# Bidirectional delta-rule and gated linear attention blocks with feed-forward layers

A Trainium2 kernel in Tile, and a series of changes to it. Each change is traced through the code, then its result is given.

The first section runs a delta-rule layer for eight head groups. Python generators are advanced round by round: `stream` issues the dense projections, `side` jobs evacuate and convolve them, `prep` inverts triangular blocks, `seq` carries the state through six chunks in both directions, and `onorm` normalises and gates the result into `oD`. Dense products split each operand into a high and a low F32R part and accumulate three products in PSUM, while the scalar and vector engines evacuate PSUM and the Pool engine shares the elementwise work. Later sections apply a feed-forward layer, a gated linear attention layer and a second feed-forward layer to the resident `xT` tiles. Tile orders engines by tracked tile accesses; pool tags with a fixed `bufs` limit how many tiles of a kind are live.

## The inputs

The reference program's inputs, by name, type and shape:

~~~text
x: float32 [1, 512, 1024]
c: float32 [1, 1024]
ctx: float32 [1, 256, 1024]
c_ctx: float32 [1024]
ada_w: float32 [2, 1024, 6144]
ada_b: float32 [2, 6144]
norm_mix_g: float32 [2, 1024]
norm_ffn_g: float32 [2, 1024]
ffn_w1: float32 [2, 1024, 4096]
ffn_w2: float32 [2, 4096, 1024]
dn_w_in: float32 [1, 1024, 6208]
dn_conv_w: float32 [1, 4096, 5]
dn_a_log: float32 [1, 2, 16]
dn_dt_bias: float32 [1, 2, 16]
dn_norm_g: float32 [1, 128]
dn_w_out: float32 [1, 2048, 1024]
gla_w_in: float32 [1, 1024, 3104]
gla_gate_w2: float32 [1, 2, 16, 512]
gla_gate_b2: float32 [1, 2, 512]
gla_norm_g: float32 [1, 256]
gla_w_out: float32 [1, 1024, 1024]
attn_w_in: float32 [0, 1024, 1536]
attn_q_norm_g: float32 [0, 128]
attn_k_norm_g: float32 [0, 128]
attn_w_out: float32 [0, 1024, 1024]
~~~

## The kernel

This version passes the check below. Parts that the changes do not touch are left out, as marked.

~~~python
import math
from contextlib import ExitStack
import numpy as np
import concourse.bass as bass
import concourse.tile as tile
from concourse import mybir
F32 = mybir.dt.float32
F32R = mybir.dt.float32r
U32 = mybir.dt.uint32
AF = mybir.ActivationFunctionType
ALU = mybir.AluOpType
PSUM = bass.MemoryType.PSUM
P = 128
NT = 768
NCTX = 256
NX = 512
NCH = 6
NG = 770
NPE = 32
EPS = 1e-6
SPL_ALL = ((0, 256), (256, 512))
SPL_X = ((256, 512),)
G_2I = 0
G_LVL = 1
NGC = 8
def cg(c):
    return c * P + (2 if c >= 2 else 0)
# ... lines 28 to 50 left out
class Dev:
    def __init__(self, tc, I, O):
        self.tc, self.nc, self.I, self.O = tc, tc.nc, I, O
        self.dve = tc.nc.vector
        self.act = tc.nc.scalar
        self.pool = tc.nc.gpsimd
        self.pe = tc.nc.tensor
        self.n = 0
    def nm(self, s):
        self.n += 1
        return f"{s}{self.n}"
    def tt(self, o, a, b, op, eng=None):
        (eng or self.dve).tensor_tensor(o, a, b, op=op)
    def stt(self, o, a, s, b, op0, op1):
        self.dve.scalar_tensor_tensor(o, a, s, b, op0=op0, op1=op1)
    def dump(self, name, ap):
        if name in self.O:
            self.nc.sync.dma_start(self.O[name], ap)
def body(tc, I, O):
    D = Dev(tc, I, O)
    nc, dve, act, pool, pe, nm, tt, stt = D.nc, D.dve, D.act, D.pool, D.pe, D.nm, D.tt, D.stt
    MUL, ADD, SUB, MAX, MIN = ALU.mult, ALU.add, ALU.subtract, ALU.max, ALU.min
    with ExitStack() as top:
        cp = top.enter_context(tc.tile_pool(reuse_waits="tile", name="cp", bufs=1))
        wpools = [top.enter_context(tc.tile_pool(reuse_waits="tile", name="wp", bufs=3))]
        hxp = top.enter_context(tc.tile_pool(reuse_waits="tile", name="hxp", bufs=8))
        psd = top.enter_context(tc.tile_pool(reuse_waits="tile", name="psd", bufs=2, space=PSUM))
        PS = dict(w=0, xb=0)
        drp = top.enter_context(tc.tile_pool(reuse_waits="tile", name="drp", bufs=1, space=bass.MemoryType.DRAM))
        def mm(out, lhsT, rhs, start=True, stop=True):
            pe.matmul(out, lhsT, rhs, start=start, stop=stop, skip_group_check=True)
        def ps512():
            return psd.tile([P, 512], F32, name=nm("d512"), tag="d512")
        def ps256():
            if PS["pair"] is None:
                return PS["c"].tile([P, 256], F32, name=nm("d256"), tag="d256", bufs=2)
            if not PS["pair"]:
                t = PS["c"].tile([P, 2, 256], F32, name=nm("d256"), tag="d256", bufs=1)
                PS["pair"] = [t[:, 1], t[:, 0]]
            return PS["pair"].pop()
        def psm(tag="c"):
            if PS["nc"] == 4 and PS["pair"] is None:
                tag = "c"
            return PS["c"].tile([P, 512], F32, name=nm(tag), tag=tag, bufs={"c": PS["nc"], "n": 1, "s": 2}[tag])
        def ps_scope(es, pair, nc_=4):
            PS["nc"] = nc_
            PS["c"] = es.enter_context(tc.tile_pool(reuse_waits="tile", name=nm("psc"), bufs=4, space=PSUM))
            PS["pair"] = [] if pair else None
        small = cp.tile([P, 160], F32, name="small")
# ... lines 100 to 105 left out
        ones = cp.tile([P, P], F32, name="ones")
        dve.memset(ones, 1.0)
        identR = cp.tile([P, P], F32R, name="identR")
        ident = identR.bitcast(F32)
        ecol = cp.tile([P, 4], F32, name="ecol")
# ... lines 111 to 115 left out
        sc = cp.tile([P, 8, 32], F32, name="sc")
        dve.memset(sc, 0.0)
        th = cp.tile([P, 8, 2], F32, name="cth")
# ... lines 119 to 121 left out
        mods = cp.tile([P, 2, 6, 8, 2], F32, name="mods")
        apend = []
        def ada_flush():
            while apend:
                l, part, m, ps, row = apend.pop()
                mm(ps[:, P:P + 2], row, ccol[:, 3:5])
                tt(mods[:, l, part, m, :], ps[:, P:P + 2], adab[:, l, part * 8 + m:part * 8 + m + 1].broadcast_to([P, 2]), ADD)
        def ada(l, part, m, tag="n"):
            ada_flush()
            ps = psm(tag)
            for hf in range(2):
                r = wpools[-1].tile([P, 4, P], F32, name=nm("aw"), tag="wr")
# ... lines 134 to 143 left out
        def ada_some(n, tag="n"):
            for _ in range(min(n, len(rest))):
                ada(0, *rest.pop(0), tag)
        def ada_vec(n, ap, adp, cB):
            for _ in range(min(n, len(vrest))):
# ... lines 149 to 151 left out
                for hf in range(2):
                    w = ap.tile([P, 512], F32, name=nm("avw"), tag="wr")
                    nc.sync.dma_start(w, row[:, hf * 512:hf * 512 + 512])
                    ws.append(w)
                for s in range(2):
                    p = adp.tile([P, 1024], F32, name=nm("avp"), tag="avp")
# ... lines 158 to 164 left out
        def weights(wd, hf, nb):
            wp = wpools[-1]
            r = wp.tile([P, 4, P], F32, name=nm("wr"), tag="wr")
            nc.sync.dma_start(r, wd[:, hf * 4:hf * 4 + 4])
            PS["w"] = (PS["w"] + 1) % (nb + PS["xb"])
            if PS["w"] >= nb:
                wp, nb = PS["xp"], PS["xb"]
            wh = wp.tile([P, 4, P], F32R, name=nm("wh"), tag="wh", bufs=nb)
            wl = wp.tile([P, 4, P], F32R, name=nm("wl"), tag="wl", bufs=nb)
            act.copy(wh, r)
            tt(wl, r, wh.bitcast(F32), SUB, dve if hf and PS["nc"] == 3 else pool)
            return wh, wl
        def dstep(outs, spl, wh, wl, k4, k, nk, xh, xl, shared=False):
            for (w, x) in ((wh, xh), (wh, xl), (wl, xh)):
                for (o, n), ps in zip(spl, outs):
                    first = k == 0 and w is wh and x is xh and not (shared and n == 256)
                    lst = k == nk - 1 and w is wl
                    mm(ps[:, :n], w[:, k4, :], x[:, o:o + n], start=first, stop=lst)
        def dense(wd, nk, rhs, spl, evac, last=None):
            outs = []
            for (o, n) in spl:
                outs.append(ps512() if n == 512 else ps256())
            for hf in range(nk // 4):
                wh, wl = weights(wd, hf, 2 * len(wpools))
                for k4 in range(4):
                    k = hf * 4 + k4
                    dstep(outs, spl, wh, wl, k4, k, nk, *rhs(k))
            evac(outs)
        def split(src_f32, hi, lo, eng=None):
            act.copy(hi, src_f32)
            tt(lo, src_f32, hi.bitcast(F32), SUB, eng or pool)
        def hx_tiles():
            a = [hxp.tile([P, NT], F32R, name=nm("hh"), tag="hh") for _ in range(8)]
            b = [hxp.tile([P, NT], F32R, name=nm("hl"), tag="hl") for _ in range(8)]
            return a, b
        def norm_mod(getx, sqsum, l, gi, p_shift, p_scale, spl, tp, inplace=False, pre=None, post=None):
            t0, t1 = spl[0][0], spl[-1][0] + spl[-1][1]
            rst = tp.tile([P, NT], F32, name=nm("rst"), tag="n3")
# ... lines 203 to 207 left out
            ac = tp.tile([P, 8, 2], F32, name=nm("ac"), tag="ac")
# ... lines 209 to 215 left out
            for kt in range(8):
# ... lines 217 to 220 left out
                t = getx(kt) if inplace else tp.tile([P, NT], F32, name=nm("nt"), tag="n3")
# ... lines 222 to 234 left out
        def sq_acc(acc, x, first, spl, tp, last=False):
            pieces = spl if last else ((spl[0][0], spl[-1][0] + spl[-1][1] - spl[0][0]),)
            if first:
                for (o, n) in pieces:
                    act.activation(acc[:, o:o + n], x[:, o:o + n], AF.Square)
            else:
                s = tp.tile([P, NT], F32, name=nm("sq"), tag="n3")
                for (o, n) in pieces:
                    act.activation(s[:, o:o + n], x[:, o:o + n], AF.Square)
                    tt(acc[:, o:o + n], acc[:, o:o + n], s[:, o:o + n], ADD)
        oD = drp.tile([16, P, NT], F32, name="oD")
        yD = drp.tile([8, P, NT], F32, name="yD")
        with ExitStack() as dn:
            ps_scope(dn, True, 2)
            dc = dn.enter_context(tc.tile_pool(reuse_waits="tile", name="dc", bufs=1))
            RA = dc.tile([P, NT], F32R, name="RA")
            biasE = dc.tile([P, NCH, 2, 16], F32, name="biasE")
            neG = dc.tile([P, NCH, 2, 16], F32, name="neG")
            tailb = dc.tile([P, NCH, 2, 16], F32, name="tailb")
            eGl = dc.tile([P, NCH, 2, 16], F32, name="eGl")
            eG = dc.tile([P, NCH, 2, 16], F32, name="eG")
            with tc.tile_pool(reuse_waits="tile", name="x0", bufs=1) as x0p, tc.tile_pool(reuse_waits="tile", name="n3", bufs=3) as n3:
                sqs = x0p.tile([P, NT], F32, name="sqs0")
                xt0 = x0p.tile([P, 8, NT], F32, name="xt0")
# ... lines 259 to 261 left out
                with tc.tile_pool(reuse_waits="tile", name="wps", bufs=16) as wps:
# ... lines 263 to 265 left out
                    def pre(kt):
                        ada(0, 1, kt)
                        ada(0, 0, kt, "s")
                    def post(kt, hh, hl):
                        if kt == 0:
                            outs4.extend([(ps256(), ps512()), None])
                            outs4.extend([None, None])
                        if kt % 4 == 0:
                            for i in range(1):
                                w4[i] = weights(first4[i], kt // 4, 8)
                        for i in range(1):
                            dstep(outs4[i], SPL_ALL, *w4[i], kt % 4, kt, 8, hh, hl, i % 2 == 1)
                    rhs = norm_mod(lambda k: xt0[:, k], sqs, 0, 0, 0, 1, SPL_ALL, n3, True, pre, post)
                    wpools.pop()
            crt = wpools[0].tile([P, 4, P], F32, name="crt", tag="wr")
            nc.sync.dma_start(crt, I["cstr"])
            dve.tensor_copy(identR, crt[:, 0])
            cR = dc.tile([P, 3, P], F32R, name="cR")
            dve.tensor_copy(cR, crt[:, 1:4])
            mbR, selR = [cR[:, 0], cR[:, 1]], cR[:, 2]
            cm = dc.tile([P, 3, P], F32, name="cm")
            nc.sync.dma_start(cm, I["cst"])
            im1, mup, mlo = cm[:, 0], cm[:, 1], cm[:, 2]
            convw = dc.tile([P, 32, 5], F32, name="convw")
            nc.sync.dma_start(convw, I["convw"])
            dve.tensor_scalar(dng, dng, 0.5, None, op0=MUL)
            with tc.tile_pool(reuse_waits="tile", name="gt", bufs=1) as gt:
                scm = gt.tile([P, 2, NT], F32, name="scm")
                nc.sync.dma_start(scm, I["scm"])
                lend = gt.tile([P, 2, P], F32, name="lend")
                nc.sync.dma_start(lend, I["lend"])
                l127, l0 = lend[:, 0], lend[:, 1]
                coef = gt.tile([P, 1], F32, name="coef")
                act.activation(coef, gcol[:, 1:2], AF.Exp)
                dve.tensor_scalar(coef, coef, -1.0, None, op0=MUL)
                z = gt.tile([P, NT], F32, name="gz")
                e = gt.tile([P, NT], F32, name="ge")
                GB = gt.tile([P, NT], F32, name="GB")
                def ev(outs):
                    for (o, n), ps in zip(SPL_ALL, outs):
                        dve.tensor_scalar(z[:, o:o + n], ps[:, :n], gcol[:, 0:1], ccol[:, 2:3], op0=ADD, op1=MUL)
# ... lines 307 to 317 left out
                colT = gt.tile([P, NCH, P], F32, name="colT")
# ... lines 319 to 336 left out
            hd1 = dn.enter_context(tc.tile_pool(reuse_waits="tile", name="hd1", bufs=1))
            t4p = dn.enter_context(tc.tile_pool(reuse_waits="tile", name="t4p", bufs=3))
            sp = dn.enter_context(tc.tile_pool(reuse_waits="tile", name="sp", bufs=3))
            t2p = dn.enter_context(tc.tile_pool(reuse_waits="tile", name="t2p", bufs=1))
            hd2 = dn.enter_context(tc.tile_pool(reuse_waits="tile", name="hd2", bufs=2))
            cv3 = dn.enter_context(tc.tile_pool(reuse_waits="tile", name="cv3", bufs=4))
            rps = []
            for i in range(1):
                t = dc.tile([P, 774], F32, name=f"rp{i}")
# ... lines 346 to 348 left out
            LC = dc.tile([P, 2, 12, 64], F32, name="LC")
# ... lines 350 to 352 left out
            ready = {}
            def pmm(out, lhsT, rhs, start=True, stop=True):
                pin(pe.matmul(out, lhsT, rhs, start=start, stop=stop, skip_group_check=True))
            def idle(n):
                for _ in range(n):
                    yield
            def nat(src, dst_ap, scale=None):
                for c0, cn in ((0, 4), (4, 2)):
                    ps = psm("n")
# ... lines 362 to 370 left out
            def conv(ft, outs, bite, done):
# ... lines 372 to 375 left out
                cv = cv3.tile([P, NG], F32, name=nm("cv"), tag="c3")
# ... lines 377 to 379 left out
                for n, tap in enumerate((0, 1, 3, 4)):
                    stt(cv, rp[:, tap:tap + NG], w[:, tap:tap + 1], cv, MUL, ADD)
                    if n % bite == bite - 1:
                        yield
                t = cv3.tile([P, NG], F32, name=nm("tn"), tag="c3")
                act.activation(t, cv, AF.Tanh, scale=0.5)
                yield
                yield from done(cv, t)
            def norms(g, n):
                W, dst = ready[g, "W"]
                act.activation(W[:, 0:n], W[:, 0:n], AF.Ln)
                sk = sp.tile([P, NCH], F32, name=nm("sk"), tag="sk", bufs=3)
                act.activation(sk, W[:, 0:6], AF.Exp, scale=0.5)
                act.activation(W[:, 0:n], W[:, 0:n], AF.Exp, scale=-0.5)
                rk2 = sp.tile([P, NCH], F32, name=nm("rk"), tag="rk", bufs=3)
                tb = sp.tile([P, NCH, 2, 2], F32, name=nm("tb"), tag="tb", bufs=3)
                tt(rk2, W[:, 0:6], W[:, 0:6], MUL)
                tt(tb, tailb[:, :, :, 2 * g:2 * g + 2],
                   rk2.unsqueeze(2).unsqueeze(3).broadcast_to([P, NCH, 2, 2]), MUL)
                ready[g, "KT"] = (dst, rk2, sk, tb)
            def kq_done(g, kind):
                def done(cv, t):
                    while state["seqdone"] < g - 2:
                        yield
                    dst = hd2.tile([P, NG], F32, name=nm(kind), tag=kind)
                    stt(dst, t, 1.0, cv, ADD, MUL)
                    yield
                    sq = cv
                    act.activation(sq, dst, AF.Square)
                    yield from idle(2)
                    ps = psm("n")
                    for c in range(NCH):
                        o = cg(c)
                        pmm(ps[:, 2 * c:2 * c + 2], sq[:, o:o + P], ones[:, 0:2])
                    ss = ps[:, 0:2 * NCH].rearrange("p (c t) -> p c t", t=2)[:, :, 0]
                    if kind == "KT":
                        W = sp.tile([P, 18], F32, name=nm("W"), tag="W", bufs=2)
                        dve.tensor_scalar(W[:, 0:6], ss, 4 * EPS, None, op0=ADD)
                        ready[g, "W"] = (W, dst)
                        if g < 2:
                            norms(g, 6)
                    else:
                        wq = sp.tile([P, NCH], F32, name=nm("wq"), tag="wq", bufs=3)
                        dve.tensor_scalar(wq, ss, 4 * EPS, 512 * EPS, op0=ADD, op1=MUL)
                        ready[g, "QT"] = (dst, wq)
                    yield
                return done
            def v_done(g, hh):
                def done(cv, t):
                    stt(t, t, 1.0, cv, ADD, MUL)
                    yield
                    yield
                    while (g, "KT") not in ready:
                        yield
                    if hh == 0:
                        ready[g, "Vn"] = hd2.tile([P, NCH, 2, P], F32, name=nm("Vn"), tag="Vn")
                    yield from nat(t, ready[g, "Vn"][:, :, hh, :], ready[g, "KT"][2])
                    ready[g, "V", hh] = True
                return done
            def zev(g, hh, outs):
                while g > 0 and (g - 1, "of", hh) not in ready:
                    yield
                sz = cv3.tile([P, NT], F32, name=nm("sz"), tag="sz", bufs=2)
                for (o, n), ps in zip(SPL_ALL, outs):
                    act.activation(sz[:, o:o + n], ps[:, :n], AF.Tanh, scale=0.5)
                    stt(sz[:, o:o + n], sz[:, o:o + n], 1.0, ps[:, :n], ADD, MUL)
                ready[g, "sz", hh] = sz
                state["evac"] += 1
                yield
            def adag():
                while rest:
                    part, m = rest.pop(0)
                    ps = psm("n")
                    for hf in range(2):
                        r = wpools[-1].tile([P, 4, P], F32, name=nm("aw"), tag="wr")
# ... lines 455 to 458 left out
                    row = sp.tile([P, P], F32, name=nm("arow"), tag="arow", bufs=1)
# ... lines 460 to 465 left out
            def prep(g, xb):
                Es_, As = [], []
                N = hd1.tile([P, NCH, 2, P], F32, name=nm("N"), tag="N")
                n = 2 * P
                def dec(c0, E, hd):
                    d, hh = hd // 2, hd % 2
                    r = 32 * d + 2 * g + hh
                    ps = psm()
                    pmm(ps[:, :n], selR[:, r:r + 1].broadcast_to([P, P]), RA[:, c0 * P:c0 * P + n], stop=False)
                    pmm(ps[:, :n], identR, mbR[d].unsqueeze(1).broadcast_to([P, 2, P]), start=False)
                    for c in range(2):
                        act.activation(E[:, hd, c, :], ps[:, c * P:(c + 1) * P], AF.Exp,
                                       bias=biasE[:, c0 + c, d, 2 * g + hh:2 * g + hh + 1])
                for c0 in (0, 2, 4):
                    E = t4p.tile([P, 4, 2, P], F32, name=nm("E"), tag="t4")
# ... lines 481 to 487 left out
                    QT = ready[g, "QT"][0]
                    Es = t2p.tile([P, 2, 2, P], F32, name=nm("Es"), tag="t2")
# ... lines 490 to 496 left out
                    KK = sp.tile([P, 2, P], F32, name=nm("KK"), tag="KK", bufs=2)
                    tt(KK, pv[:, 0], im1.unsqueeze(1).broadcast_to([P, 2, P]), MUL)
                    A = hd1.tile([P, 2, 4, P], F32, name=nm("A"), tag="A", bufs=6)
# ... lines 500 to 505 left out
                NdC = t4p.tile([P, 32, 32], F32, name=nm("NdC"), tag="t4")
# ... lines 507 to 515 left out
                Y = hd2.tile([P, 12, P], F32, name=nm("Y"), tag="N")
# ... lines 517 to 522 left out
                X = t4p.tile([P, 32, 32], F32, name=nm("X"), tag="t4")
                dve.transpose(X.rearrange("p i j -> p j i"), NdC.rearrange("p s j -> p j s"))
                yield
                for k in range(1, 31):
                    w = 31 - k
                    tmp = sp.tile([P, 256], F32, name=nm("tmp"), tag="KK", bufs=2)
# ... lines 529 to 538 left out
                Z1 = t4p.tile([P, 32, 32], F32, name=nm("Z1"), tag="t4")
                Z2 = t4p.tile([P, 32, 32], F32, name=nm("Z2"), tag="t4")
# ... lines 541 to 547 left out
                ZM = t4p.tile([P, 24, 32], F32, name=nm("ZM"), tag="t4")
# ... lines 549 to 552 left out
                def s32(ps):
                    return ps[:, 0:384].rearrange("p (s i) -> p s i", s=12)
                ps = psm()
                for p_ in range(12):
                    pmm(ps[:, p_ * 32:(p_ + 1) * 32], Y[:, p_], ZM[:, p_])
                    if p_ == 5:
                        yield
                for q in range(4):
                    act.copy(Y[qr[q], :, 32 * (q ^ 1):32 * (q ^ 1) + 32], s32(ps)[qr[q]])
                yield
                act.copy(LC[qr[0], :, :, 0:32], ZM[qr[0]].rearrange("p (t s) j -> p t s j", t=2))
                act.copy(LC[qr[3], :, :, 32:64], ZM[qr[3]].rearrange("p (t s) j -> p t s j", t=2))
                pb = psm()
                for p_ in range(12):
                    pmm(pb[:, p_ * 32:(p_ + 1) * 32], Y[:, p_], ZM[:, 12 + p_])
                    if p_ == 5:
                        act.copy(LC[qr[1], 0, :, 32:64], Z2[qr[1], fs[1]])
                        act.copy(LC[qr[1], 1, :, 32:64], Z2[qr[1], bs[1]])
                        act.copy(LC[qr[2], 0, :, 0:32], Z1[qr[2], bs[2]])
                        act.copy(LC[qr[2], 1, :, 0:32], Z1[qr[2], fs[2]])
                        yield
                sb = s32(pb)
                dve.transpose(LC[qr[1], 0, :, 0:32], sb[qr[0]])
                dve.transpose(LC[qr[2], 0, :, 32:64], sb[qr[3]])
                act.copy(LC[qr[1], 1, :, 0:32], sb[qr[1]])
                act.copy(LC[qr[2], 1, :, 32:64], sb[qr[2]])
                yield
                for q in range(4):
                    act.copy(Y[qr[q], :, 32 * (q ^ 1):32 * (q ^ 1) + 32], sb[qr[q]])
                for q in range(4):
                    tt(Y[qr[q], :, 32 * q:32 * q + 32], Z1[qr[q], fs[q]], Z2[qr[q], bs[q]], ADD)
                hf = [slice(0, 64), slice(64, 128)]
                for dst, t in ((Nf, 0), (Y, 1)):
                    pss = []
                    for b6 in range(2):
                        ps = psm()
                        for p_ in range(6):
                            pmm(ps[:, p_ * 64:(p_ + 1) * 64], Nf[:, 6 * b6 + p_], LC[:, t, 6 * b6 + p_])
                        pss.append(ps)
                        yield
                    for b6 in range(2):
                        pv = pss[b6][:, 0:384].rearrange("p (s i) -> p s i", s=6)
                        act.copy(dst[hf[0], 6 * b6:6 * b6 + 6, 64:128], pv[hf[0]])
                        act.copy(dst[hf[1], 6 * b6:6 * b6 + 6, 0:64], pv[hf[1]])
                    yield
                ready[g, "Y"] = (Y, As)
                state["prepped"] = g
            def kn_nat(g):
                Kn = hd1.tile([P, NCH, P], F32, name=nm("Kn"), tag="Kn")
                yield from nat(ready[g, "KT"][0], Kn)
                ready[g, "Kn"] = Kn
            def seq(g):
                KT, rk2, sk, tb = ready[g, "KT"]
                QT = ready[g, "QT"][0]
                Y, As = ready[g, "Y"]
                Vn, Kn = ready[g, "Vn"], ready[g, "Kn"]
                oN = hd1.tile([P, NCH, 2, P], F32, name=nm("oN"), tag="oN")
                ready[g, "oN"] = oN
                done = [False] * NCH
                S = [None, None]
                order = [list(range(6)), [1, 0, 5, 4, 3, 2]]
                r0 = 2 * g
                def h2(a_):
                    return a_.rearrange("p (h v) -> p h v", h=2)
                def pre(h):
# ... lines 618 to 621 left out
                    U = sp.tile([P, 2, P], F32, name=nm("U"), tag="U", bufs=2)
                    tt(U, Y[:, 2 * c:2 * c + 2], (mup if d == 0 else mlo).unsqueeze(1).broadcast_to([P, 2, P]), MUL, pool)
                    Kt = None
                    if step < 5:
                        Kt = sp.tile([P, 2, P], F32, name=nm("Kt"), tag="Kt", bufs=2)
# ... lines 627 to 629 left out
                def kx(h, p2, x, Kt):
                    step, d = divmod(h, 2)
                    c = order[d][step]
                    if step < 5:
                        for hh in range(2):
                            pmm(p2[:, hh * P:(hh + 1) * P], Kt[:, hh], x[:, hh])
                        Sn = sp.tile([P, 2 * P], F32, name=nm("S"), tag=f"S{d}", bufs=2)
                        if step == 0:
                            act.copy(Sn, p2[:, 0:256])
                        else:
                            for hh in range(2):
                                hs = slice(hh * P, (hh + 1) * P)
                                stt(Sn[:, hs], S[d][:, hs], eGl[:, c, d, r0 + hh:r0 + hh + 1], p2[:, hs], MUL, ADD)
                        S[d] = Sn
                    for hh in range(2):
                        pmm(p2[:, 256 + hh * P:256 + (hh + 1) * P], As[c // 2][:, c % 2, 2 * d + hh, :], x[:, hh])
                    if not done[c]:
                        done[c] = True
                        if step == 0:
                            act.copy(oN[:, c], h2(p2[:, 256:512]))
                            return
                    tt(oN[:, c], oN[:, c], h2(p2[:, 256:512]), ADD)
                nx = pre(0)
                prev = None
                for h in range(12):
                    step, d = divmod(h, 2)
                    c = order[d][step]
                    ks = slice(cg(c), cg(c) + P)
                    U, Kt = nx
                    if step == 0:
                        R = Vn[:, c]
                    else:
                        p1 = psm("s")
                        pmm(p1[:, 0:256], KT[:, ks], S[d])
                        R = sp.tile([P, 2, P], F32, name=nm("R"), tag="R", bufs=2)
                        for hh in range(2):
                            stt(R[:, hh], p1[:, hh * P:(hh + 1) * P], neG[:, c, d, r0 + hh:r0 + hh + 1], Vn[:, c, hh], MUL, ADD)
                        pmm(p1[:, 256:512], QT[:, ks], S[d])
                    if prev is not None:
                        kx(*prev)
                    if step > 0:
                        for hh in range(2):
                            pq = p1[:, 256 + hh * P:256 + (hh + 1) * P]
                            sg = eG[:, c, d, r0 + hh:r0 + hh + 1]
                            if not done[c]:
                                act.activation(oN[:, c, hh], pq, AF.Copy, scale=sg)
                            else:
                                stt(oN[:, c, hh], pq, sg, oN[:, c, hh], MUL, ADD)
                    if h == 11:
                        state["seqdone"] = g
                    yield
                    nx = pre(h + 1)
                    yield
                    p2 = psm("s")
                    for hh in range(2):
                        pmm(p2[:, hh * P:(hh + 1) * P], U[:, hh], R[:, hh])
                    x = sp.tile([P, 2, P], F32, name=nm("xv"), tag="xv", bufs=2)
                    act.copy(x, h2(p2[:, 0:256]))
                    prev = (h, p2, x, Kt)
                    yield
                kx(*prev)
                yield
            def onorm(g):
                oN = ready[g, "oN"]
                wq = ready[g, "QT"][1]
                yield
                if g < 6:
                    while (g + 2, "W") not in ready:
                        yield
                    ss = ready[g + 2, "W"][0][:, 6:18].rearrange("p (h c) -> p h c", h=2)
                else:
                    ss = sp.tile([P, 2, NCH], F32, name=nm("ss"), tag="ss", bufs=1)
                ts = []
                for hh in range(2):
                    sq = cv3.tile([P, NCH, P], F32, name=nm("osq"), tag="c3")
                    act.activation(sq, oN[:, :, hh, :], AF.Square)
                    ts.append(sq)
                yield
                for hh in range(2):
                    dve.tensor_reduce(ss[:, hh, :], ts[hh], axis=mybir.AxisListType.X, op=ADD)
                    stt(ss[:, hh], ss[:, hh], 1.0 / 128, wq, MUL, ADD)
                yield
                if g < 6:
                    norms(g + 2, 18)
                else:
                    act.activation(ss, ss, AF.Ln)
                    act.activation(ss, ss, AF.Exp, scale=-0.5)
                yield
                for hh in range(2):
                    tt(ts[hh], oN[:, :, hh, :], ss[:, hh, :].unsqueeze(2).broadcast_to([P, NCH, P]), MUL, dve if g > 6 else pool)
                yield
                ready[g, "on"] = True
                for hh in range(2):
                    while (g, "sz", hh) not in ready:
                        yield
                    sz = ready[g, "sz", hh]
                    f = cv3.tile([P, NT], F32, name=nm("of"), tag="c3")
                    for c0, cn in ((0, 4), (4, 2)):
                        yield
                        ps = psm("n")
                        for c in range(cn):
                            pin(pe.transpose(ps[:, c * P:(c + 1) * P], ts[hh][:, c0 + c, :], ident))
                        stt(f[:, c0 * P:(c0 + cn) * P], ps[:, :cn * P], dng, sz[:, c0 * P:(c0 + cn) * P], MUL, MUL)
                    nc.sync.dma_start(oD[2 * g + hh], f)
                    ready[g, "of", hh] = True
            side = []
            def wo_in():
                for k in range(8):
                    t = cv3.tile([P, NT], F32, name=nm("ol"), tag="c3")
                    nc.sync.dma_start(t, oD[k])
                    oh.append((hxp.tile([P, NT], F32R, name=nm("oh"), tag="hh"),
                               hxp.tile([P, NT], F32R, name=nm("olo"), tag="hl")))
                    split(t, *oh[k], dve if k % 2 else pool)
            def evy(mt, outs):
                t = cv3.tile([P, NT], F32, name=nm("yp"), tag="c3")
                for (o, n), ps in zip(SPL_ALL, outs):
                    act.copy(t[:, o:o + n], ps[:, :n])
                nc.sync.dma_start(yD[mt], t)
                state["evac"] += 1
                yield
            oh = []
            def job(kind, g, hh=0):
                if kind == "k":
                    return I["dn_qkv"][8 + g], rhs, lambda o: conv(8 + g, o, 2 if g < 1 else 1, kq_done(g, "KT"))
                if kind == "q":
                    return I["dn_qkv"][g], rhs, lambda o: conv(g, o, 2 if g < 1 else 1, kq_done(g, "QT"))
                if kind == "v":
                    return I["dn_qkv"][16 + 2 * g + hh], rhs, lambda o: conv(16 + 2 * g + hh, o, 1, v_done(g, hh))
                if kind == "z":
                    return I["dn_z"][2 * g + hh], rhs, lambda o: zev(g, hh, o)
                return I["dn_wo"][g, 0], lambda k: oh[k], lambda o: evy(g, o)
            plan = [[job("k", 0), job("q", 0), job("v", 0, 0), job("v", 0, 1), job("k", 1), job("q", 1)]]
            for g in range(6):
                plan.append([job("v", g + 1, 0), job("v", g + 1, 1), job("k", g + 2), job("q", g + 2), job("z", g, 0), job("z", g, 1)])
            plan.append([job("v", 7, 0), job("v", 7, 1)] + [job("z", g, hh) for g in (6, 7) for hh in range(2)])
            plan.append([job("w", mt) for mt in range(8)])
            def stream():
                jobs = [j for p in plan for j in p]
                nw = weights(jobs[0][0], 0, 2)
                for n, (wd, rh, fin) in enumerate(jobs):
                    while state["evac"] < n:
                        yield False
                    outs = [ps256(), ps512()]
                    for hf in range(2):
# ... lines 774 to 778 left out
                        for k4 in range(4):
                            k = hf * 4 + k4
                            xh, xl = rh(k)
                            for (w, x) in ((wh, xh), (wh, xl), (wl, xh)):
                                for (o, nn), ps in zip(SPL_ALL, outs):
                                    pmm(ps[:, :nn], w[:, k4, :], x[:, o:o + nn], start=k == 0 and w is wh and x is xh,
                                        stop=k == 7 and w is wl)
                            if k == 7:
                                side.insert(0, fin(outs))
                            yield True
            def advance():
                for s_ in list(side):
                    try:
                        next(s_)
                    except StopIteration:
                        side.remove(s_)
# ... lines 795 to 802 left out
            for g in range(-1, 8):
# ... lines 804 to 806 left out
                while True:
                    if g >= 0 and sq_ is None and state["prepped"] >= g and (g, "V", 0) in ready and (g, "V", 1) in ready and (g, "Kn") in ready:
                        sq_ = seq(g)
                    if sq_ is not None and sq_ != 1:
                        try:
                            next(sq_)
                        except StopIteration:
                            sq_ = 1
                            side.append(onorm(g))
                            if g < 7:
                                side.append(kn_nat(g + 1))
                    if left and next(dense_s):
                        left -= 1
                    if started < 7 and state["prepped"] >= started and state["seqdone"] >= started - 1:
                        started += 1
                        side.append(prep(started, xmid if started == 1 else xslow))
                    advance()
                    if not left:
                        if g < 0:
                            side.append(kn_nat(0))
# ... lines 827 to 833 left out
        xp = top.enter_context(tc.tile_pool(reuse_waits="tile", name="xp", bufs=1))
        sqs = xp.tile([P, NT], F32, name="sqs")
        xT = [xp.tile([P, NT], F32, name=f"xT{i}") for i in range(8)]
# ... lines 837 to 839 left out
        adp = adx.enter_context(tc.tile_pool(reuse_waits="tile", name="adp", bufs=1))
        cB = adp.tile([P, 2, 1024], F32, name="cB")
        def res_add(mt, outs, spl, l, part):
            for (o, n), ps in zip(spl, outs):
                s = 1 if o == 0 else 0
                stt(xT[mt][:, o:o + n], ps[:, :n], mods[:, l, part, mt, s:s + 1], xT[mt][:, o:o + n], MUL, ADD)
        with ExitStack() as es:
            n3 = es.enter_context(tc.tile_pool(reuse_waits="tile", name="n3b", bufs=3))
            adw = es.enter_context(tc.tile_pool(reuse_waits="tile", name="adw", bufs=4))
            osp = es.enter_context(tc.tile_pool(reuse_waits="tile", name="osp", bufs=8))
            ps_scope(es, False)
            oh = []
            for k in range(8):
                t = n3.tile([P, NT], F32, name=nm("ol"), tag="n3")
                nc.sync.dma_start(t, oD[8 + k])
                oh.append((osp.tile([P, NT], F32R, name=nm("oh"), tag="hh"),
                           osp.tile([P, NT], F32R, name=nm("olo"), tag="hl")))
                split(t, *oh[k], dve if k >= 6 else pool)
            for s in range(2):
                nc.scalar.dma_start(cB[:, s], I["crow"][s:s + 1].broadcast_to([P, 1024]))
                t = adp.tile([P, 1024], F32, name=nm("avp"), tag="avp")
# ... lines 861 to 864 left out
            for mt in range(8):
                t = n3.tile([P, NT], F32, name=nm("yl"), tag="n3")
# ... lines 867 to 871 left out
                def ev(outs):
                    res_add(mt, outs, SPL_ALL, 0, 2)
                    sq_acc(sqs, xT[mt], mt == 0, SPL_ALL, n3, mt == 7)
# ... lines 875 to 878 left out
        def ffn(l, spl):
            t0, t1 = spl[0][0], spl[-1][0] + spl[-1][1]
            with ExitStack() as es:
                n3 = es.enter_context(tc.tile_pool(reuse_waits="tile", name="n3c", bufs=4))
                gp = es.enter_context(tc.tile_pool(reuse_waits="tile", name="gp", bufs=10))
                ps_scope(es, False)
                wpools.append(es.enter_context(tc.tile_pool(reuse_waits="tile", name="wpf", bufs=4)))
                es.callback(wpools.pop)
                rhs = norm_mod(lambda k: xT[k], sqs, l, 2 + l, 3, 4, spl, n3)
                for qd in range(4):
                    gt_ = []
                    for m in range(8):
                        gh = gp.tile([P, NT], F32R, name=nm("gh"), tag="gh")
                        gl = gp.tile([P, NT], F32R, name=nm("gl"), tag="gl")
                        def ev(outs):
                            t = n3.tile([P, NT], F32, name=nm("ft"), tag="n3")
                            for (o, n), ps in zip(spl, outs):
                                act.activation(t[:, o:o + n], ps[:, :n], AF.Relu)
                            tv = t[:, t0:t1]
                            act.activation(tv, tv, AF.Square)
                            act.copy(gh[:, t0:t1], tv)
                            tt(gl[:, t0:t1], tv, gh[:, t0:t1].bitcast(F32), SUB)
# ... lines 901 to 905 left out
                        def ev2(outs):
                            res_add(mt, outs, spl, l, 5)
                            if qd == 3 and l == 0:
                                sq_acc(sqs, xT[mt], mt == 0, spl, n3, mt == 7)
# ... lines 910 to 916 left out
        with ExitStack() as es:
            n3 = es.enter_context(tc.tile_pool(reuse_waits="tile", name="n3g", bufs=3))
            ps_scope(es, False, 3)
            rhs = norm_mod(lambda k: xT[k], sqs, 1, 1, 0, 1, SPL_ALL, n3)
            gc = es.enter_context(tc.tile_pool(reuse_waits="tile", name="gc", bufs=1))
            gcst = gc.tile([P, NGC, P], F32, name="gcst")
            nc.sync.dma_start(gcst, I["gcst"])
            scm = gc.tile([P, NT], F32, name="scm2")
            nc.sync.dma_start(scm, I["scm"][:, 0])
            gb2 = gc.tile([P, 2, 4], F32, name="gb2")
            nc.sync.dma_start(gb2, I["gb2"])
            dve.tensor_scalar(gng, gng, 0.5, None, op0=MUL)
            w2h = gc.tile([P, 2, 512], F32R, name="w2h")
            w2l = gc.tile([P, 2, 512], F32R, name="w2l")
            lowh = gc.tile([P, NT], F32R, name="lowh")
            lowl = gc.tile([P, NT], F32R, name="lowl")
            with tc.tile_pool(reuse_waits="tile", name="gtmp", bufs=1) as gtmp:
                w2 = gtmp.tile([P, 2, 512], F32, name="w2")
                nc.sync.dma_start(w2, I["gw2"])
                split(w2, w2h, w2l)
                lowf = gtmp.tile([P, NT], F32, name="lowf")
                def ev(outs):
                    for (o, n), ps in zip(SPL_ALL, outs):
                        act.copy(lowf[:, o:o + n], ps[:, :n])
                dense(I["gla_low"], 8, rhs, SPL_ALL, ev)
                split(lowf, lowh, lowl)
            PS["xp"], PS["xb"] = es.enter_context(tc.tile_pool(reuse_waits="tile", name="wpx", bufs=1)), 1
            g2 = es.enter_context(tc.tile_pool(reuse_waits="tile", name="g2", bufs=2))
            g1 = es.enter_context(tc.tile_pool(reuse_waits="tile", name="g1", bufs=1))
            def gproj(h):
                B = []
                for d in range(2):
                    z = n3.tile([P, NT], F32, name=nm("gz"), tag="n3")
# ... lines 950 to 956 left out
                    e = n3.tile([P, NT], F32, name=nm("ge"), tag="n3")
# ... lines 958 to 961 left out
                    b = g2.tile([P, NT], F32, name=nm("gb"), tag=f"gb{d}")
# ... lines 963 to 967 left out
                q = g2.tile([P, 512], F32, name=nm("gq"), tag="gq")
                def evq(outs):
                    act.activation(q, outs[0], AF.Copy, scale=128.0 ** -0.5)
                dense(I["gla_qk"][h], 8, rhs, SPL_X, evq)
                v = g2.tile([P, NCH, 256], F32, name=nm("gv"), tag="gv")
                vTs = []
                for vt in range(2):
                    vT = n3.tile([P, NT], F32, name=nm("vT"), tag="n3")
                    def evv(outs):
                        for (o, n), ps in zip(SPL_ALL, outs):
                            act.copy(vT[:, o:o + n], ps[:, :n])
                    dense(I["gla_v"][2 * h + vt], 8, rhs, SPL_ALL, evv)
                    vTs.append(vT)
                k = g2.tile([P, NT], F32, name=nm("gk"), tag="gk")
                def evk(outs):
                    for (o, n), ps in zip(SPL_ALL, outs):
                        act.copy(k[:, o:o + n], ps[:, :n])
# ... lines 985 to 992 left out
            def gcore(h, st):
                q, k, v, B = st
                A = g1.tile([P, 4, P], F32, name=nm("gA"), tag="gA")
                def qk(kt_, qt_):
                    ps = psm()
                    for c in range(4):
                        mm(ps[:, c * P:(c + 1) * P], kt_[:, c * P:(c + 1) * P], qt_[:, c * P:(c + 1) * P])
                    return ps.rearrange("p (c i) -> p c i", c=4)
                ps = qk(k[:, NCTX:], q)
                tt(A, ps, gcst[:, G_2I:G_2I + 1].broadcast_to([P, 4, P]), MUL)
                for n in range(7):
                    s = 64 >> n
                    nb = 512 // (2 * s)
                    ek = g2.tile([P, 512], F32, name=nm("ek"), tag="e5", bufs=4)
                    eq = g2.tile([P, 512], F32, name=nm("eq"), tag="e5", bufs=4)
# ... lines 1008 to 1025 left out
                for d in range(2):
                    b = B[d]
                    qd = g1.tile([P, 512], F32, name=nm("qd"), tag=f"qd{d}")
# ... lines 1029 to 1034 left out
                    kd = g1.tile([P, NCH, P], F32, name=nm("kd"), tag="kd")
# ... lines 1036 to 1038 left out
                    el = g2.tile([P, NCH, 1], F32, name=nm("el"), tag="el")
                    act.activation(el, lst, AF.Exp, scale=1.0 / 16)
                    kn = g2.tile([P, NCH, P], F32, name=nm("kn"), tag="kn")
# ... lines 1042 to 1046 left out
                    S = None
                    for step in range(5):
# ... lines 1049 to 1051 left out
                        Sn = g1.tile([P, 256], F32, name=nm("gS"), tag=f"gS{d}", bufs=5)
# ... lines 1053 to 1056 left out
                        S = Sn
                        Ss[d][order[d][step + 1]] = S
                ots = g2.tile([P, 2, 512], F32, name=nm("go"), tag="go", bufs=2)
# ... lines 1060 to 1069 left out
            def gfin(h, ots):
                ps = psm("n")
                for vt in range(2):
                    sq = g2.tile([P, 512], F32, name=nm("gsq"), tag="e5", bufs=4)
                    act.activation(sq, ots[:, vt], AF.Square)
                    mm(ps, ones, sq, start=vt == 0, stop=vt == 1)
                rs = g2.tile([P, 512], F32, name=nm("grs"), tag="e5", bufs=4)
                act.activation(rs, ps, AF.Ln, bias=e_eps, scale=1.0 / 256)
                act.activation(rs, rs, AF.Exp, scale=-0.5)
                for vt in range(2):
                    sz = g2.tile([P, 512], F32, name=nm("gsz"), tag="gsz")
                    def evz(outs):
                        act.activation(sz, outs[0], AF.Tanh, scale=0.5)
                        stt(sz, sz, 1.0, outs[0], ADD, MUL)
# ... lines 1084 to 1099 left out
            for k_ in range(8):
                t = n3.tile([P, NT], F32, name=nm("ol"), tag="n3")
                nc.sync.dma_start(t[:, NCTX:], oD[k_, :, 0:NX])
                hi = hxp.tile([P, NT], F32R, name=nm("oh"), tag="hh")
                lo = hxp.tile([P, NT], F32R, name=nm("olo"), tag="hl")
# ... lines 1105 to 1107 left out
                def ev3(outs):
                    res_add(mt, outs, SPL_X, 1, 2)
                    sq_acc(sqs, xT[mt], mt == 0, SPL_X, n3, mt == 7)
# ... lines 1111 to 1117 left out
def blocks(w):
    k, m = w.shape
    return np.ascontiguousarray(w.reshape(k // P, P, m // P, P).transpose(2, 1, 0, 3))
def prep(x, c, ctx, c_ctx, ada_w, ada_b, norm_mix_g, norm_ffn_g, ffn_w1, ffn_w2,
# ... lines 1122 to 1124 left out
    C = np.ascontiguousarray
# ... lines 1126 to 1173 left out
def kernel(**inputs):
# ... lines 1175 to 1178 left out
    I = {k: nc.dram_tensor(k, a.shape, mybir.dt.from_np(a.dtype), kind="ExternalInput").ap() for k, a in arrays.items()}
    O = {"out": nc.dram_tensor("out", (P, 8, NX), F32, kind="ExternalOutput").ap()}
# ... lines 1181 to 1186 left out
~~~

## The check

Each version is built for the chip and then run in the instruction-level simulator with its race detector on. The run must end, and the outputs must be finite and agree with the reference within bounds. A version can fail by a data race (a PSUM bank conflict among them), a semaphore race, a deadlock, NaN or inf, wrong values, a read of memory that it has not written, or a refusal by the build. The simulator fills memory that was never written with NaN and refuses most reads of bytes that still belong to an earlier tile. Tile gives a tile its slot at its first write; tiles of one tag take their slots in the order in which the code first writes them, while other ready work may be reordered; a deadlock over slots is found when the kernel is built.

## Change 1, to the kernel above

~~~diff
--- before.py
+++ after.py
@@ -767,8 +767,6 @@
                 jobs = [j for p in plan for j in p]
                 nw = weights(jobs[0][0], 0, 2)
                 for n, (wd, rh, fin) in enumerate(jobs):
-                    while state["evac"] < n:
-                        yield False
                     outs = [ps256(), ps512()]
                     for hf in range(2):
                         wh, wl = nw
@@ -785,7 +783,7 @@
                                         stop=k == 7 and w is wl)
                             if k == 7:
                                 side.insert(0, fin(outs))
-                            yield True
+                            yield
             def advance():
                 for s_ in list(side):
                     try:
@@ -815,7 +813,8 @@
                             side.append(onorm(g))
                             if g < 7:
                                 side.append(kn_nat(g + 1))
-                    if left and next(dense_s):
+                    if left:
+                        next(dense_s)
                         left -= 1
                     if started < 7 and state["prepped"] >= started and state["seqdone"] >= started - 1:
                         started += 1
~~~

The change removes the wait on `state["evac"]` from `stream`, so each job takes its PSUM tiles at once and every step of the generator counts against `left`. Two things are to be checked: whether each job's `outs` is read before a later job needs its `d512` or `d256` slot, and whether the wait in `zev` for `ready[g - 1, "of", hh]` ends before `stream` needs that job's tiles back.

`ps256` cuts one `d256` tile (`bufs=1`) into two halves. `post` takes one half, so jobs 1 and 2, 3 and 4, and so on share a tile. By `plan`, z(6,0), z(6,1), z(7,0) and z(7,1) are jobs 44 to 47: z(6,1) and z(7,0) share one tile, and z(7,1) needs the next. With the `evac` test gone, `stream` writes z(7,1)'s matmuls straight after z(7,0)'s, whether or not `zev(7, 0)` has read its half.

`zev(7, 0)` polls for `ready[6, "of", 0]`, set by `onorm(6)` once its first half is stored. `seq(6)` alone takes 37 yields and `onorm(6)` seven more up to that point, while z(7,0) ends at step 40 of its pass. So z(7,1)'s matmuls stand ahead of `onorm(6)`'s transposes and, where `seq(6)` starts some rounds into the pass, of its last matmuls; `pin`, whose lines are left out, wraps them all and by its name holds them in written order.

The circle closes. z(7,1) waits for the `d256` slot; that waits for `zev(7, 0)`; that needs an `sz` slot, both held by group 6; those wait for `onorm(6)`'s `stt`, whose transposes, like the last `U` readers of `seq(6)`, queue behind z(7,1).

Verdict: it deadlocks.

Result: the version deadlocked.

~~~text
DeadlockException: Deadlock detected!
Tile U1850_9269 (needed by I-9270, InstTensorTensor from kernel.py::63) is waiting for a slot of tag 'U' of pool 'sp' (bufs=2); all of that tag's slots are held by U1825_9155, U1840_9216.
Tile wh1852_9273 (needed by I-9275, InstTensorCopy from kernel.py::174) is waiting for a slot of tag 'wh' of pool 'wp' (bufs=2); all of that tag's slots are held by wh1818_9117, wh1837_9203.
Tile sz1920_9505 (needed by I-9506, InstActivation from kernel.py::444) is waiting for a slot of tag 'sz' of pool 'cv3' (bufs=2); all of that tag's slots are held by sz1754_8821, sz1796_9028.
Tile wr1933_9604 (needed by I-9605, InstDMACopy from kernel.py::168) is waiting for a slot of tag 'wr' of pool 'wp' (bufs=3); all of that tag's slots are held by wr1851_9271, wr1912_9466, wr1924_9533.
[cut]
~~~

## Change 2, to the kernel above

~~~diff
--- before.py
+++ after.py
@@ -633,6 +633,9 @@
                     if step < 5:
                         for hh in range(2):
                             pmm(p2[:, hh * P:(hh + 1) * P], Kt[:, hh], x[:, hh])
+                    for hh in range(2):
+                        pmm(p2[:, 256 + hh * P:256 + (hh + 1) * P], As[c // 2][:, c % 2, 2 * d + hh, :], x[:, hh])
+                    if step < 5:
                         Sn = sp.tile([P, 2 * P], F32, name=nm("S"), tag=f"S{d}", bufs=2)
                         if step == 0:
                             act.copy(Sn, p2[:, 0:256])
@@ -641,8 +644,6 @@
                                 hs = slice(hh * P, (hh + 1) * P)
                                 stt(Sn[:, hs], S[d][:, hs], eGl[:, c, d, r0 + hh:r0 + hh + 1], p2[:, hs], MUL, ADD)
                         S[d] = Sn
-                    for hh in range(2):
-                        pmm(p2[:, 256 + hh * P:256 + (hh + 1) * P], As[c // 2][:, c % 2, 2 * d + hh, :], x[:, hh])
                     if not done[c]:
                         done[c] = True
                         if step == 0:
@@ -661,16 +662,16 @@
                     else:
                         p1 = psm("s")
                         pmm(p1[:, 0:256], KT[:, ks], S[d])
+                        pmm(p1[:, 256:512], QT[:, ks], S[d])
                         R = sp.tile([P, 2, P], F32, name=nm("R"), tag="R", bufs=2)
                         for hh in range(2):
                             stt(R[:, hh], p1[:, hh * P:(hh + 1) * P], neG[:, c, d, r0 + hh:r0 + hh + 1], Vn[:, c, hh], MUL, ADD)
-                        pmm(p1[:, 256:512], QT[:, ks], S[d])
                     if prev is not None:
                         kx(*prev)
                     if step > 0:
                         for hh in range(2):
                             pq = p1[:, 256 + hh * P:256 + (hh + 1) * P]
-                            sg = eG[:, c, d, r0 + hh:r0 + hh + 1]
+                            sg = neG[:, c, d, r0 + hh:r0 + hh + 1]
                             if not done[c]:
                                 act.activation(oN[:, c, hh], pq, AF.Copy, scale=sg)
                             else:
@@ -683,7 +684,7 @@
                     p2 = psm("s")
                     for hh in range(2):
                         pmm(p2[:, hh * P:(hh + 1) * P], U[:, hh], R[:, hh])
-                    x = sp.tile([P, 2, P], F32, name=nm("xv"), tag="xv", bufs=2)
+                    x = sp.tile([P, 2, P], F32, name=nm("xv"), tag="xv", bufs=1)
                     act.copy(x, h2(p2[:, 0:256]))
                     prev = (h, p2, x, Kt)
                     yield
@@ -716,8 +717,8 @@
                     act.activation(ss, ss, AF.Exp, scale=-0.5)
                 yield
                 for hh in range(2):
-                    tt(ts[hh], oN[:, :, hh, :], ss[:, hh, :].unsqueeze(2).broadcast_to([P, NCH, P]), MUL, dve if g > 6 else pool)
-                yield
+                    tt(ts[hh], oN[:, :, hh, :], ss[:, hh, :].unsqueeze(2).broadcast_to([P, NCH, P]), MUL)
+                yield from idle(3)
                 ready[g, "on"] = True
                 for hh in range(2):
                     while (g, "sz", hh) not in ready:
~~~

The change issues the `As` and `QT` matmuls earlier in `seq`, scales the `QT` product by `neG`, gives `xv` one buffer, and in `onorm` moves the scaling to the vector engine with a three-round idle. Two things are to be checked: whether `oN` receives the `QT` product with the right factor, and whether the `c3` tiles in `ts` are released before later `c3` tiles need their slots.

`R` is formed by `stt` with `neG`, `MUL` and `ADD` on `Vn`: `neG` is the negated decay, so the state's prediction is taken away from V. The `QT` product is the state's contribution to the output and was scaled by `eG`. It now goes into `oN` through `sg = neG[...]`, by the Copy activation or by `stt`, in every half-step with `step > 0`, ten of twelve. `kx` still adds the `As` product with its sign unchanged. `oN` therefore holds the local term minus the state term instead of their sum. The square and norm in `onorm` cannot undo that, since only one of two summands is flipped. The moved `QT` matmul itself is sound: it fills columns 256 to 511 of `p1` and still uses `S[d]` before `kx` runs.

The two `ts` tiles take two of four `c3` slots. A convolution beside them takes the other two, and `f` gets the one that the convolution's own `stt` in `done` frees, `cv` or `t`. One `xv` buffer suffices, as `kx(*prev)` reads `x` before the next is written. The run ends, with wrong numbers in the output.

Verdict: it gives wrong values.

Result: the version gave wrong values.

~~~text
output 0 (1, 512, 1024): relative error 2.273e-01 (under 2e-2 is asked for); farthest at (0, 2, 495): 77.52446746826172 for -42.9310188293457
~~~

## Change 3, to the kernel above

~~~diff
--- before.py
+++ after.py
@@ -562,38 +562,35 @@
                 yield
                 act.copy(LC[qr[0], :, :, 0:32], ZM[qr[0]].rearrange("p (t s) j -> p t s j", t=2))
                 act.copy(LC[qr[3], :, :, 32:64], ZM[qr[3]].rearrange("p (t s) j -> p t s j", t=2))
+                act.copy(LC[qr[1], 0, :, 32:64], Z2[qr[1], fs[1]])
+                yield
                 pb = psm()
                 for p_ in range(12):
                     pmm(pb[:, p_ * 32:(p_ + 1) * 32], Y[:, p_], ZM[:, 12 + p_])
-                    if p_ == 5:
-                        act.copy(LC[qr[1], 0, :, 32:64], Z2[qr[1], fs[1]])
-                        act.copy(LC[qr[1], 1, :, 32:64], Z2[qr[1], bs[1]])
-                        act.copy(LC[qr[2], 0, :, 0:32], Z1[qr[2], bs[2]])
-                        act.copy(LC[qr[2], 1, :, 0:32], Z1[qr[2], fs[2]])
-                        yield
                 sb = s32(pb)
                 dve.transpose(LC[qr[1], 0, :, 0:32], sb[qr[0]])
                 dve.transpose(LC[qr[2], 0, :, 32:64], sb[qr[3]])
                 act.copy(LC[qr[1], 1, :, 0:32], sb[qr[1]])
                 act.copy(LC[qr[2], 1, :, 32:64], sb[qr[2]])
-                yield
+                act.copy(LC[qr[2], 0, :, 0:32], Z1[qr[2], bs[2]])
                 for q in range(4):
                     act.copy(Y[qr[q], :, 32 * (q ^ 1):32 * (q ^ 1) + 32], sb[qr[q]])
+                yield
+                act.copy(LC[qr[1], 1, :, 32:64], Z2[qr[1], bs[1]])
+                act.copy(LC[qr[2], 1, :, 0:32], Z1[qr[2], fs[2]])
                 for q in range(4):
                     tt(Y[qr[q], :, 32 * q:32 * q + 32], Z1[qr[q], fs[q]], Z2[qr[q], bs[q]], ADD)
+                yield
                 hf = [slice(0, 64), slice(64, 128)]
                 for dst, t in ((Nf, 0), (Y, 1)):
-                    pss = []
                     for b6 in range(2):
                         ps = psm()
                         for p_ in range(6):
                             pmm(ps[:, p_ * 64:(p_ + 1) * 64], Nf[:, 6 * b6 + p_], LC[:, t, 6 * b6 + p_])
-                        pss.append(ps)
-                        yield
-                    for b6 in range(2):
-                        pv = pss[b6][:, 0:384].rearrange("p (s i) -> p s i", s=6)
+                        pv = ps[:, 0:384].rearrange("p (s i) -> p s i", s=6)
                         act.copy(dst[hf[0], 6 * b6:6 * b6 + 6, 64:128], pv[hf[0]])
                         act.copy(dst[hf[1], 6 * b6:6 * b6 + 6, 0:64], pv[hf[1]])
+                        yield
                     yield
                 ready[g, "Y"] = (Y, As)
                 state["prepped"] = g
~~~

The change regroups the tail of `prep`: the copies into `LC` and `Y` move, the yields shift, and each `ps` of the last loop is evacuated right after its matmuls. Two things are to be checked: whether every block of `LC` is written before the matmuls that read it, and whether the copies into `Nf` for one `b6` leave intact what the next `b6` reads.

Ten copies and transposes fill `LC` in this tail: two from `ZM`, four from `Z1` and `Z2`, four from `sb`. The new order still has all ten, with the same sources and targets. Three stand before `pb`, five after its matmuls and two after the `Y` copies. The last precedes `for dst, t in ((Nf, 0), (Y, 1))`, whose matmuls are the only printed readers of `LC[:, t]`, and Tile orders those reads after the writes. `Z1` and `Z2` were already read by the final `tt` into `Y`, so the later copies hold no `t4` slot longer relative to that last read.

For one `b6` the matmuls read `Nf[:, 6 * b6 + p_]` with `p_` from 0 to 5. The copies write `6 * b6:6 * b6 + 6`, the same six blocks. With `b6` = 0 they touch blocks 0 to 5, while the next `b6` reads 6 to 11, so nothing it reads is changed. In the `t` = 1 pass the copies go to `Y`, and `Nf` is complete in both orders. Each `ps` is evacuated before the following `psm()`, so the two `c` slots rotate freely.

Verdict: it passes the check.

Result: the version passed the check.

## Change 4, to the kernel above

~~~diff
--- before.py
+++ after.py
@@ -692,13 +692,8 @@
             def onorm(g):
                 oN = ready[g, "oN"]
                 wq = ready[g, "QT"][1]
-                yield
-                if g < 6:
-                    while (g + 2, "W") not in ready:
-                        yield
-                    ss = ready[g + 2, "W"][0][:, 6:18].rearrange("p (h c) -> p h c", h=2)
-                else:
-                    ss = sp.tile([P, 2, NCH], F32, name=nm("ss"), tag="ss", bufs=1)
+                ss = sp.tile([P, 2, NCH], F32, name=nm("ss"), tag="ss", bufs=2)
+                yield
                 ts = []
                 for hh in range(2):
                     sq = cv3.tile([P, NCH, P], F32, name=nm("osq"), tag="c3")
~~~

The change makes `onorm` take its own two-buffered `ss` tile for every `g`, instead of a view of `W` of group `g + 2` after a wait for it. Two things are to be checked: whether every column of `ready[g + 2, "W"]` that `norms(g + 2, 18)` reads is written by then, and whether `ss` holds the inverse square root when `tt` scales `oN` by it.

`W` has 18 columns. `kq_done` writes six of them, `dve.tensor_scalar(W[:, 0:6], ss, 4 * EPS, None, op0=ADD)`. In the kernel above, `onorm` filled the other twelve by reducing into the view `W[:, 6:18]`. Now the reduction goes to a separate `ss`, and no printed line writes columns 6 to 17 before `norms(g + 2, 18)` reads them. Yet `norms(g + 2, 18)` stays, and its first line, `act.activation(W[:, 0:n], W[:, 0:n], AF.Ln)`, reads all 18.

This happens first in `onorm(0)` with the `W` of group 2. Groups 0 and 1 called `norms(g, 6)` only, so their use of the two `W` slots never wrote those columns either. The bytes still belong to whatever lay there before `sp` was opened, and the simulator refuses the read. On a chip the values of those twelve columns would, by the printed lines, go no further than `norms` itself.

The second place is a real fault as well. For `g < 6` no Ln or Exp touches `ss`, so `tt` multiplies `oN` by the mean square plus `wq`, not by its inverse root. It is met second, since `tt` follows `norms` by a yield and wrong values show only in the output.

Verdict: it reads memory that it has not written, or goes out of bounds.

Result: the version read memory that it had not written, or went out of bounds.

~~~text
RuntimeError: Attempt to read data for sbuf tensor W497_2645 (id: 394) accessed memory that's potentially conflicting with
  - aw80_462 (line 133, 
~~~

## Change 5, to the kernel above

~~~diff
--- before.py
+++ after.py
@@ -633,6 +633,9 @@
                     if step < 5:
                         for hh in range(2):
                             pmm(p2[:, hh * P:(hh + 1) * P], Kt[:, hh], x[:, hh])
+                    for hh in range(2):
+                        pmm(p2[:, 256 + hh * P:256 + (hh + 1) * P], As[c // 2][:, c % 2, 2 * d + hh, :], x[:, hh])
+                    if step < 5:
                         Sn = sp.tile([P, 2 * P], F32, name=nm("S"), tag=f"S{d}", bufs=2)
                         if step == 0:
                             act.copy(Sn, p2[:, 0:256])
@@ -641,8 +644,6 @@
                                 hs = slice(hh * P, (hh + 1) * P)
                                 stt(Sn[:, hs], S[d][:, hs], eGl[:, c, d, r0 + hh:r0 + hh + 1], p2[:, hs], MUL, ADD)
                         S[d] = Sn
-                    for hh in range(2):
-                        pmm(p2[:, 256 + hh * P:256 + (hh + 1) * P], As[c // 2][:, c % 2, 2 * d + hh, :], x[:, hh])
                     if not done[c]:
                         done[c] = True
                         if step == 0:
@@ -661,10 +662,10 @@
                     else:
                         p1 = psm("s")
                         pmm(p1[:, 0:256], KT[:, ks], S[d])
+                        pmm(p1[:, 256:512], QT[:, ks], S[d])
                         R = sp.tile([P, 2, P], F32, name=nm("R"), tag="R", bufs=2)
                         for hh in range(2):
                             stt(R[:, hh], p1[:, hh * P:(hh + 1) * P], neG[:, c, d, r0 + hh:r0 + hh + 1], Vn[:, c, hh], MUL, ADD)
-                        pmm(p1[:, 256:512], QT[:, ks], S[d])
                     if prev is not None:
                         kx(*prev)
                     if step > 0:
@@ -717,6 +718,7 @@
                 yield
                 for hh in range(2):
                     tt(ts[hh], oN[:, :, hh, :], ss[:, hh, :].unsqueeze(2).broadcast_to([P, NCH, P]), MUL, dve if g > 6 else pool)
+                yield
                 yield
                 ready[g, "on"] = True
                 for hh in range(2):
~~~

The change issues the `As` matmuls before the state update in `kx` and the `QT` matmul before `R` is formed, and adds one yield to `onorm`. Two things are to be checked: whether the first halves of `p1` and `p2` keep their values while the second halves are written, and whether the `c3` tiles in `ts` are released before later `c3` tiles need their slots.

`p1` and `p2` are each [P, 512] fp32, one PSUM bank. Every `pmm` here is a single product with `start=True`. The Trainium skill's PSUM page says that such a matmul clears the bank's `has_written` bits but not its data, and bytes it does not write stay readable. No later matmul accumulates onto the first half of either tile, so cleared bits cost nothing. `QT` writes columns 256 to 511 of `p1`, and `R`'s `stt` then reads 0 to 255. In `kx` the `As` products likewise leave the `Kt` products for `Sn` intact. `As` needs only `x`, and `QT` uses the same `S[d]` as before: it is still written ahead of `kx(*prev)`, which replaces the other direction's state.

`c3` has four slots, and `ts` holds two for one more round. A convolution beside it takes two, `cv` and `t`. In `v_done` the `stt` is the last reader of `cv`, in `kq_done` that of `t`; neither needs `f`, so a slot comes back for `f`. The transposes release `ts[0]` and then `ts[1]`, and `f` goes after its store. The other users of `c3`, `wo_in` and `evy`, free their tiles by their own split and store, which wait for no later `f`. The yield only moves where these instructions are written.

Verdict: it passes the check.

Result: the version passed the check.
